# A change to a kernel

A Trainium2 kernel in raw Bass. Each change is traced through the code before it is run; then its result is given, and at the end why.

## The inputs

From the reference program:

~~~python
D_MODEL = 1024
BATCH = 1
SEQ = 256
DEPTH = 1
LA_HEADS = 4
LA_DK = 128
LA_DV = 128
LA_QK = LA_HEADS * LA_DK
LA_V = LA_HEADS * LA_DV
CONV_K = 4
CHUNK = 64
DIFF_HEADS = 4
DIFF_DH = 64
DIFF_DV = 2 * DIFF_DH
DIFF_QK = DIFF_HEADS * 2 * DIFF_DH
DIFF_V = DIFF_HEADS * DIFF_DV
Q_BLOCK = 128
NUM_BUCKETS = 32
MAX_DISTANCE = 128
D_MIX = LA_V + DIFF_V
SPLIT_SIZES = [3 * LA_QK if False else 2 * LA_QK + LA_V, LA_V, LA_HEADS, LA_HEADS, DIFF_QK, DIFF_QK, DIFF_V]
SPLIT_IDX = [int(s) for s in np.cumsum(SPLIT_SIZES)[:-1]]
IN_DIM = int(sum(SPLIT_SIZES))
LA_CONV_DIM = 2 * LA_QK + LA_V
D_FF = -(-(8 * D_MODEL // 3) // 256) * 256
NORM_EPS = 1e-6
LEFT_CHUNKS = 8
BAND = (LEFT_CHUNKS + 1) * CHUNK
N_HEADS = 8
HEAD_DIM = 64
D_ATTN = N_HEADS * HEAD_DIM
D_CONV = 512
CONV_K_2 = 31
MAX_REL = 128
D_FF_2 = 2816
FFN_CONV_K = 3
EPS = 1e-6
NEG_INF = -1e30
IN_WIDTHS = (D_ATTN, D_ATTN, D_ATTN, D_CONV, D_CONV, D_MODEL, D_MODEL)
_drawn_inputs = setup_inputs
def setup_inputs(seed=0):
    out = dict(first_inputs(seed))
    for name, value in second_inputs(seed + 1).items():
        if name != "x":
            out[name + "_2"] = value
    return out
def setup_inputs(seed=0):
    import zlib
    import numpy as np
    out = dict(_drawn_inputs(seed))
    spreads = {}
    factors = {'lambda_k1': 23.064,
     'lambda_q2': 27.836,
     'lambda_k2': 47.149,
     'b_ada_2': 3.566,
     'b_in_2': 8.0,
     'b_dw_conv_2': 8.0,
     'b_conv_ln_2': 23.326,
     'b_conv_o_2': 8.0,
     'b_dw_ffn_2': 8.0,
     'lambda_q1': 8.0}
    for name, (base, spread) in spreads.items():
        noise = np.random.default_rng([zlib.crc32(name.encode()), seed]).standard_normal(out[name].shape)
        drawn = base * np.exp(spread * noise) if base else spread * noise
        out[name] = __import__('jax').numpy.asarray(drawn.astype(out[name].dtype))
    for name, factor in factors.items():
        out[name] = (out[name] * factor).astype(out[name].dtype)
    return out
~~~

## The kernel

This version passes the check below. Parts that the changes do not touch are left out, as marked.

~~~python
import math
from contextlib import ExitStack
import numpy as np
import concourse.bass as bass
from concourse import mybir
F32 = mybir.dt.float32
F32R = mybir.dt.float32r
ALU = mybir.AluOpType
ACT = mybir.ActivationFunctionType
AX = mybir.AxisListType
D = 1024
T = 256
KT = 8
FT = 22
EPS = 1e-6
NEG = -1e30
def stream():
    units = []
    units += [("s", "w_in", f) for f in range(8)]
    units += [("v", "w_in_v", u) for u in range(4)]
    units += [("s", "w_in_qk", f) for n in range(4) for f in (n, n + 4)]
    units += [("s", "w_in", f) for f in range(8, 12)]
# ... lines 23 to 31 left out
    units = out
    def ffn(up, down, extra):
        out = []
        for j in range(FT):
            for x in [("s", up, j), ("s", up, FT + j)] + ([("m", down, j - 1)] if 0 < j <= FT - 4 else []):
                out.append(x)
                if j > 1 and extra and (len(out) % 3 or j > 16):
                    out.append(extra.pop(0))
        assert not extra
        return out + [("m", down, j) for j in range(FT - 4, FT)]
# ... lines 42 to 52 left out
COLS = [
# ... lines 54 to 58 left out
COL = {}
NCOL = 0
# ... lines 61 to 63 left out
CONST = ["ident", "tri", "blk", "ones", "m0", "m1", "m2", "m3", "m4", "m5"]
class Queues:
    def __init__(self):
        self.q = {e: [] for e in ("pe", "dve", "act", "pool", "sp")}
        self.n = {}
    def add(self, eng, fn, *waits, sem=None, inc=1):
        sem = sem or eng
        if inc:
            self.n[sem] = self.n.get(sem, 0) + inc
        self.q[eng].append((waits, fn, sem, inc))
        return (sem, self.n.get(sem, 0))
# ... lines 75 to 89 left out
def _flat(x):
    for y in x:
        if y is None:
            continue
        if isinstance(y, tuple) and len(y) == 2 and isinstance(y[0], str):
            yield y
        else:
            yield from _flat(y)
def bc(ap, n):
    return ap.unsqueeze(2).to_broadcast([ap.shape[0], ap.shape[1], n])
def rep(ap, n):
    return ap.unsqueeze(1).to_broadcast([ap.shape[0], n, ap.shape[1]])
def program(nc, x_d, w_d, cols_d, const_d, bias1_d, bias2_d, rows_d, out_d):
    units = stream()
    NU = len(units)
    RAW, HL, LEAD = 6, 5, 3
    Q = Queues()
    add = Q.add
    with ExitStack() as ctx:
        def sb(name, shape, dt=F32):
            return ctx.enter_context(nc.sbuf_tensor(name, shape, dt))
# ... lines 111 to 113 left out
        X = sb("X", [128, 2, 1024])
        XN = sb("XN", [128, 2, 1024])
        hh = sb("hh", [128, KT, T], F32R)
        hl = sb("hl", [128, KT, T], F32R)
        mh = sb("mh", [128, KT, T], F32R)
        ml = sb("ml", [128, KT, T], F32R)
        fh = sb("fh", [128, 4, T], F32R)
        fl = sb("fl", [128, 4, T], F32R)
# ... lines 122 to 126 left out
        NAR = 19968
        arena = sb("arena", [128, NAR])
        banks = [ctx.enter_context(nc.psum_tensor(f"bank{i}", [128, 512], F32)) for i in range(8)]
        def K(name):
            return const[:, CONST.index(name), :]
        def col(name, i=0, n=1):
            return cols[:, COL[name] + i:COL[name] + i + n]
        small_at = [0]
        def tiny(n):
            a = small_at[0]
            small_at[0] += n
            assert small_at[0] <= 512
            return small[:, a:a + n]
        def region(start, *shape):
            n = int(np.prod(shape))
            assert start + n <= NAR, (start, n)
            v = arena[:, start:start + n]
            if len(shape) == 2:
                v = v.rearrange("p (a b) -> p a b", a=shape[0])
            if len(shape) == 3:
                v = v.rearrange("p (a b c) -> p a b c", a=shape[0], b=shape[1])
            return v
        def pe(fn, *w, inc=1):
            return add("pe", fn, *w, inc=inc)
        def dve(fn, *w, inc=1):
            return add("dve", fn, *w, inc=inc)
        def act(fn, *w, inc=1):
            return add("act", fn, *w, inc=inc)
        def pool(fn, *w, inc=1):
            return add("pool", fn, *w, inc=inc)
        def tt(e, out, a, b, op, *w):
            return add(e, lambda g: g.tensor_tensor(out, a, b, op), *w)
        def ts(e, out, a, s1, op0, *w, s2=None, op1=ALU.bypass):
            return add(e, lambda g: g.tensor_scalar(out, a, s1, s2, op0, op1), *w)
        def stt(out, a, s, b, op0, op1, *w):
            return dve(lambda g: g.scalar_tensor_tensor(out=out, in0=a, scalar=s, in1=b, op0=op0, op1=op1), *w)
        def af(out, a, func, *w, scale=1.0, bias=None, accum=None):
            kw = {}
            if bias is not None:
                kw["bias"] = bias
            if accum is not None:
                kw["accum_out"] = accum
            return act(lambda g: g.activation(out, a, func, scale=scale, **kw), *w)
        def mm(out, lhsT, rhs, *w, start=True, stop=True, inc=0):
            return pe(lambda g: g.matmul(out, lhsT, rhs, start=start, stop=stop), *w, inc=inc)
        def tr(out, a, *w, inc=0):
            return pe(lambda g: g.transpose(out, a, K("ident")), *w, inc=inc)
        freed = [None] * 8
        side = [[4, 5, 6, 7], 0]
        held = set()
        def take(hold=False):
            while side[0][side[1] % len(side[0])] in held:
                side[1] += 1
            b = side[0][side[1] % len(side[0])]
            side[1] += 1
            if hold:
                held.add(b)
            return b
        slot_dma = {}
        raw_read = {}
        def load_unit(i):
            s = i % RAW
            slot_dma[i] = add("sp", lambda g: g.dma_start(raw[:, s, :], w_d[i, :, :]), raw_read.get(i - RAW),
                              sem=f"raw{s}", inc=16)
        def load(eng, sem, dst, src, *w):
            return add(eng, lambda g: g.dma_start(dst, src), *w, sem=sem, inc=16)
        t_x = [load("sp", f"x{b}", X[:, b, :], x_d[b * 128:(b + 1) * 128, :]) for b in range(2)]
# ... lines 194 to 236 left out
        def need(i, lead=LEAD):
            last = mm_units[min(order[i] + lead, len(mm_units) - 1)]
            while prepared[0] <= last:
                prepare(prepared[0])
                prepared[0] += 1
        next_unit = [0]
        def unit(kind, name, idx, lead=LEAD):
            while units[next_unit[0]][0] == "a":
                next_unit[0] += 1
            i = next_unit[0]
            assert units[i] == (kind, name, idx), (units[i], kind, name, idx)
            next_unit[0] += 1
            need(i, lead)
            return i
        def stat(i, out, rh, rl, tiles, base, w_act, *w, tok=slice(0, T)):
            s = slots[i]
            n = len(tiles)
            for m, k in enumerate(tiles):
                a = (base + m) * 128
                mm(out, whi[:, s, a:a + 128], rh[:, k, tok], hi_done[i], w_act(k), *w, start=(m == 0), stop=False)
                mm(out, whi[:, s, a:a + 128], rl[:, k, tok], start=False, stop=False)
                t = mm(out, wlo[:, s, a:a + 128], rh[:, k, tok], lo_done[i], start=False, stop=(m == n - 1),
                       inc=int(m == n - 1))
                if m == n // 2 - 1:
                    yield
            return t
        def run_all(gen):
            while True:
                try:
                    next(gen)
                except StopIteration as e:
                    return e.value
        def moving(i, outs, lh, ll, k, a, first, last, halves, w_act, *w, blocks=(0, 1), each=None):
            s = slots[i]
            for b in blocks:
                for half in range(halves):
                    c = a + 512 * half
                    o = outs[b][half]
                    t0 = slice(b * 128, (b + 1) * 128)
                    ww = [x for x in w] if first else []
                    mm(o, lh[:, k, t0], whi[:, s, c:c + 512], hi_done[i], w_act, *ww, start=first, stop=False)
                    mm(o, lh[:, k, t0], wlo[:, s, c:c + 512], lo_done[i], start=False, stop=False)
                    t = mm(o, ll[:, k, t0], whi[:, s, c:c + 512], start=False, stop=last,
                           inc=int(last or (b == blocks[-1] and half == halves - 1)))
                    if each is not None:
                        each[b, half] = t
            return t
        pw, de = tiny(16), tiny(1)
        t_pw = [pool(lambda g: g.memset(pw, -0.5)), pool(lambda g: g.memset(de, EPS))]
        xn_free = [None]
        ftmp = region(17920, 2, 4, 128)
        ftmp_free = [None, None]
        def rstd(b, srcs, t_in, r, ss):
            t = [af(XN[:, b, 512 * half:512 * half + 512], srcs[half], ACT.Square, t_in[half], xn_free[0],
                    scale=1.0 / 32, accum=ss[:, 2 * b + half:2 * b + half + 1]) for half in range(2)]
            rb = r[:, b:b + 1]
            t1 = stt(rb, ss[:, 2 * b:2 * b + 1], ss[:, 2 * b + 1:2 * b + 2], de, ALU.add, ALU.add, t, t_pw)
            return tt("pool", rb, rb, pw[:, 0:1], ALU.pow, t1, t_pw), t
        class Norm:
            def __init__(self, scale, bias=None, t_scale=None, h_free=None):
                self.scale, self.bias, self.t_scale, self.h_free = scale, bias, t_scale, h_free
                self.r, self.ss = tiny(2), tiny(4)
                self.h, self.tn = {}, {}
            def rows(self, b, t_in):
                r = self.r[:, b:b + 1]
                t_r, t_sq = rstd(b, [X[:, b, 0:512], X[:, b, 512:1024]], t_in, self.r, self.ss)
                self.tn[b] = [ts("dve", XN[:, b, 0:512], X[:, b, 0:512], r, ALU.mult, t_r, t_in, t_sq),
                              af(XN[:, b, 512:1024], X[:, b, 512:1024], ACT.Copy, t_r, t_in, t_sq, scale=r)]
            def turn(self, b):
                tok = slice(b * 128, b * 128 + 128)
                for g in range(2):
                    bank = take()
# ... lines 309 to 314 left out
                    if self.bias is None:
                        t = tt("dve", full, p, bc(self.scale[:, 4 * g:4 * g + 4], 128), ALU.mult, t_ps, self.t_scale,
                               ftmp_free[g])
                    else:
                        for n in range(4):
                            k = 4 * g + n
                            t = ts("dve", full[:, n, :], p[:, n, :], self.scale[:, k:k + 1], ALU.mult, t_ps,
                                   self.t_scale, ftmp_free[g], s2=self.bias[:, k:k + 1], op1=ALU.add)
                    freed[bank] = t
                    hi, lo = hh[:, 4 * g:4 * g + 4, tok], hl[:, 4 * g:4 * g + 4, tok]
                    t1 = af(hi, full, ACT.Copy, t, self.h_free)
                    t2 = tt("dve", lo, full, hi.bitcast(F32), ALU.subtract, t1, t, self.h_free)
                    ftmp_free[g] = [t1, t2]
                    self.h[g, b] = [t1, t2]
                xn_turned[b] = t_ps
                xn_free[0] = list(xn_turned)
            def both(self, k):
                return [self.h[k // 4, 0], self.h[k // 4, 1]]
        xn_turned = [None, None]
        def first_four(norm, name, fs):
            norm.turn(1)
            return [run_all(pair(name, fs[n:n + 2], hh, hl, norm.both)) for n in (0, 2)]
        def last_four(norm, name, ks, lh, ll, idx, toks, block_x):
            ids = [unit("m", name, k, lead=0) for k in ks]
            need(ids[3], lead=1)
            each = {}
            for b in range(2):
                for n, k in enumerate(ks):
                    t = moving(ids[n], A, lh, ll, idx(k), 0, False, n == 3, 2, toks(k), blocks=(b,), each=each)
                    if b == 1:
                        unit_read[ids[n]] = t
                        if n < 2:
                            need(ids[3], lead=2 + n)
                        if n == 2 and norm is not None:
                            norm.turn(0)
                x = block_x(b, [each[b, 0], each[b, 1]])
                if norm is not None:
                    norm.rows(b, x)
            return t
        def turns(*args):
            gens, pattern = list(args[:-1]), args[-1]
            while any(g is not None for g in gens):
                for n in pattern:
                    if gens[n] is not None and next(gens[n], "end") == "end":
                        gens[n] = None
        csilu = tiny(8)
        main_bank = [0]
        A, acc = [[None, None], [None, None]], []
        def accumulate_in(first):
            acc[:] = range(first, first + 4)
            for n in range(4):
                A[n // 2][n % 2] = banks[first + n][:, :]
        acc_freed = lambda: [freed[n] for n in acc]
        accumulate_in(0)
        side[0] = [4, 5, 6, 7, 2, 3]
        norm = Norm(col("attn_norm", 0, 8), t_scale=[t_cols])
        norm.rows(0, [t_x[0]] * 2)
        norm.rows(1, [t_x[1]] * 2)
        norm.turn(0)
        t_wbh = af(wbh[:, :], col("w_ba", 0, 64), ACT.Copy, t_cols)
        t_wbl = tt("dve", wbl[:, :], col("w_ba", 0, 64), wbh[:, :].bitcast(F32), ALU.subtract, t_wbh)
        t_csilu = af(csilu, col("c", 0, 8), ACT.Silu, t_cols)
        Qf, Kf = region(0, 4, T), region(1024, 4, T)
        Vf = region(18944, 4, T)
        qkv = [region(256 * f if f < 8 else 18944 + 256 * (f - 8), T) for f in range(12)]
        Zf = region(3072, 4, T)
        qd, kd = region(4096, 4, T), region(5120, 4, T)
        vd = region(6144, 2, 512)
        DT = region(7168, 2, 4, 128)
        LT = region(8192, 2, 4, 128)
        AT = region(9216, 2, 4, 128)
# ... lines 386 to 388 left out
        MT = region(13312, 2, 4, 128)
        B1 = region(14336, 4, 256)
        SM = region(15360, 4, 256)
        PT = region(16384, 2, 256)
# ... lines 393 to 398 left out
        U_ = vb
        t_b1 = load("act", "bias1", B1, bias1_d[:, :, :])
        t_qkv = {}
        def conv_pair(ps, f, t_ps, bank):
            done, c0 = [], []
            for n in range(2):
                p, o = ps[:, n * 256:n * 256 + 256], qkv[f + n]
                c0.append(af(o, p, ACT.Copy, t_ps, scale=col("conv", 4 * (f + n) + 3)))
            for j in range(3):
                nxt = []
                for n in range(2):
                    o = qkv[f + n]
                    nxt.append(stt(o[:, j + 1:T], ps[:, n * 256:n * 256 + T - j - 1], col("conv", 4 * (f + n) + 2 - j),
                                   o[:, j + 1:T], ALU.mult, ALU.add, c0))
                c0 = nxt
            freed[bank] = [c0]
            for n in range(2):
                o = qkv[f + n]
                t_qkv[f + n] = af(o, o, ACT.Silu, c0)
        def pair(name, fs, rh, rl, t_act):
            bank = main_bank[0] % 2
            main_bank[0] += 1
            for n, f in enumerate(fs):
                i = unit("s", name, f)
                t = yield from stat(i, banks[bank][:, n * 256:n * 256 + 256], rh, rl, range(8), 0, t_act,
                                    freed[bank] if n == 0 else None)
                unit_read[i] = t
                if n == 0:
                    yield
            return bank, t
# ... lines 429 to 431 left out
        for f in (4, 6):
            bank, t = run_all(pair("w_in", (f, f + 1), hh, hl, norm.both))
            conv_pair(banks[bank], f, t, bank)
        t_b1m = pool(lambda g: g.affine_select(out=B1, in_=B1, compare_op=ALU.is_ge, fill=NEG, base=128,
                                               pattern=[[0, 4], [-1, 256]], channel_multiplier=1), t_b1)
        side[0] = [4, 5, 6, 7]
# ... lines 438 to 449 left out
        st = {}
        v3 = lambda p: p[:, :].rearrange("p (h c) -> p h c", h=4)
        rd_free = [None, None]
        def row_bcast(b, val, mask, n, *w):
            r = Rd[:, n % 2, :, :]
            t = tt("pool", r, rep(mask, 4), bc(val[:, 4 * b:4 * b + 4], 128), ALU.mult, w, rd_free[n % 2])
            k = take()
            t = mm(banks[k][:, :], K("ones"), r, t, freed[k], inc=1)
            rd_free[n % 2] = t
            return k, t
        def moving_v(name):
            for u in range(4):
                i = unit("v", name, u)
                for n in range(2):
                    k = 2 * u + n
                    t = moving(i, [[banks[2][:, :]], [banks[3][:, :]]], hh, hl, k, 512 * n, k == 0, k == 7, 1,
                               hT_all, freed[2], freed[3])
                    if n == 0:
                        yield
                unit_read[i] = t
                yield
            return t
        def main1():
            t = yield from moving_v("w_in_v")
            t1 = af(vd[:, 0, :], banks[2][:, :], ACT.Copy, t)
            t2 = af(vd[:, 1, :], banks[3][:, :], ACT.Copy, t)
            freed[2], freed[3] = t1, t2
            st["vd"] = [t1, t2]
            for n in range(4):
                bank, t = yield from pair("w_in_qk", (n, n + 4), hh, hl, norm.both)
                t1 = af(qd[:, n, :], banks[bank][:, 0:256], ACT.Copy, t, scale=0.125)
                t2 = af(kd[:, n, :], banks[bank][:, 256:512], ACT.Copy, t)
                freed[bank] = [t1, t2]
                st["qd", n] = [t1, t2]
                yield
            for f in (8, 10):
                bank, t = yield from pair("w_in", (f, f + 1), hh, hl, norm.both)
                conv_pair(banks[bank], f, t, bank)
                yield
            for n in range(0, 4, 2):
                bank, t = yield from pair("w_in_z", (n, n + 1), hh, hl, norm.both)
                o = region(3072, 2, 512)[:, n // 2, :]
                t1 = af(o, banks[bank][:, :], ACT.Silu, t)
                freed[bank] = t1
                st["z", n // 2] = t1
                yield
            st["h_read"] = t
            while "od_done" not in st:
                yield
            for n, k in enumerate((4, 5, 6, 7)):
                i = unit("m", "w_out", k)
                t = moving(i, A, mh, ml, k, 0, n == 0, False, 2, st["mix", k], acc_freed())
                unit_read[i] = t
                yield
        def delta():
# ... lines 505 to 572 left out
            t_kv = []
            def turned(src, f):
                for b in range(2):
                    k = take()
# ... lines 577 to 593 left out
            def mask(lev, b):
                tM[b] = tt("pool", MT[:, b, :, :], LT[:, b, :, :], rep(K(f"m{lev}"), 4), ALU.mult, t_lt[b], m_read[b])
# ... lines 596 to 632 left out
            for lev in range(6):
# ... lines 634 to 637 left out
                for b in range(2):
# ... lines 639 to 646 left out
                    if lev == 0:
                        tT[b] = tt("dve", Tm[:, b, :, :], I4, p, ALU.subtract, t, t_at[b])
                        freed[k] = tT[b]
                    else:
                        ty = af(Ym[:, b, :, :], p, ACT.Copy, t, y_read[b])
                        freed[k] = ty
# ... lines 653 to 673 left out
                yield
            while 11 not in t_qkv:
                yield
            turned(Vf, 8)
# ... lines 678 to 693 left out
            S = region(18944, 2, 4, 128)
            tS = None
            oT = region(13312, 4, T)
            t_o = []
            s_read = [None, None]
            for i in range(4):
                b, o = i // 2, 64 * (i % 2)
                rows = slice(o, o + 64)
                Sc, Sn = S[:, i % 2, :, :], S[:, (i + 1) % 2, :, :]
                vn = U_[rows, b, :, :]
                tv = tu[b]
                if i:
# ... lines 706 to 711 left out
                    if i < 3:
                        tg_ = tt("pool", Sn, Sc, bc(egl[:, 4 * i:4 * i + 4], 128), ALU.mult, tS, t_egl,
                                 s_read[(i + 1) % 2])
                yield
                if i < 3:
                    k = take()
                    p = v3(banks[k])
                    for h in range(4):
                        t = mm(p[:, h, :], kdec[rows, b, h, :], U_[rows, b, h, :], tv, freed[k], inc=int(h == 3))
                    if i:
                        tSn = tt("dve", Sn, Sn, p, ALU.add, t, tg_)
                    else:
                        tSn = af(Sn, p, ACT.Copy, t)
                    freed[k] = tSn
                k = take()
                p = banks[k][:, 0:256].rearrange("p (h c) -> p h c", h=4)
                for h in range(4):
                    if i:
                        mm(p[:, h, :], Sc[:, h, :], Qf[:, h, 128 * b + o:128 * b + o + 64], t_qg, tS, freed[k],
                           start=True, stop=False)
                    t = mm(p[:, h, :], U_[rows, b, h, :], AT[rows, b, h, rows], t_at[b], tv, freed[k],
                           start=(i == 0), stop=True, inc=int(h == 3))
                s_read[i % 2] = t
                t1 = af(oT[:, :, 64 * i:64 * i + 64], p, ACT.Copy, t, m_read)
                freed[k] = t1
                t_o.append(t1)
                if i < 3:
                    tS = tSn
                yield
            st["oT"] = (oT, t_o)
        def row_stats(src, t_src, sq, eps, large):
            k = take()
            for n in range(2):
                v, o = src[:, 2 * n:2 * n + 2, :], sq[:, 2 * n:2 * n + 2, :]
                if not large:
                    t_q = tt("dve" if n else "pool", o, v, v, ALU.mult, t_src, st["od"])
                else:
                    t_q = ts("dve", o, v, 2.0 ** 64, ALU.min, t_src, s2=-2.0 ** 64, op1=ALU.max)
                    t_q = stt(o, o, 2.0 ** -16, o, ALU.mult, ALU.mult, t_q)
                for h in (2 * n, 2 * n + 1):
                    for b in range(2):
                        c = 4 * b + h
                        t = mm(banks[k][:, c:c + 1], sq[:, h, 128 * b:128 * b + 128], K("ones")[:, 0:1], t_q, freed[k],
                               inc=1)
            r, fits = tiny(8), tiny(8)
            t1 = ts("dve", r, banks[k][:, 0:8], 1.0 / 128, ALU.mult, t, s2=eps * (2.0 ** -16 if large else 1.0),
                    op1=ALU.add)
            t2 = None
            if large:
                t2 = ts("dve", fits, banks[k][:, 0:8], 2.0 ** 112, ALU.is_lt, t, s2=2.0 ** -8, op1=ALU.mult)
            freed[k] = [t1, t2]
            t1 = tt("pool", r, r, pw[:, 0:8], ALU.pow, t1, t_pw)
            if large:
                t1 = tt("dve", r, r, fits, ALU.mult, t1, t2)
            return r, t1
        lam = tiny(4)
        t_l = tt("dve", lam[:, 0:2], col("lam", 0, 2), col("lam", 2, 2), ALU.mult, t_cols)
        k = take()
        t_l = mm(banks[k][:, 0:2], K("ones"), lam[:, 0:2], t_l, t_const, freed[k], inc=1)
        t_l = af(lam[:, 0:2], banks[k][:, 0:2], ACT.Exp, t_l)
        freed[k] = t_l
        t_l = tt("dve", lam[:, 2:3], lam[:, 1:2], lam[:, 0:1], ALU.subtract, t_l)
        lam_init = 0.8 - 0.6 * math.exp(-0.3 * 0)
        t_lam = ts("dve", lam[:, 3:4], lam[:, 2:3], -lam_init, ALU.add, t_l)
        sm_cnt = [0]
        def softmax2(S2, lhs, rhs, bias, nk, w_in, w_bias, s_free):
            ks = [take(), take()]
            t = [mm(banks[ks[m]][:, 0:nk], lhs[m], rhs[m], w_in, freed[ks[m]], inc=1) for m in range(2)]
            z = sm_cnt[0] % 4
            sm_cnt[0] += 1
            mx, sm = smx[:, 4 * z:4 * z + 2], smx[:, 4 * z + 2:4 * z + 4]
            tm = []
            for m in range(2):
                tm.append(dve(lambda g, m=m: g.tensor_tensor_reduce(
                    out=S2[:, m, 0:nk], in0=banks[ks[m]][:, 0:nk], in1=bias[m], scale=1.0, scalar=-3e38,
                    op0=ALU.add, op1=ALU.max, accum_out=mx[:, m:m + 1]), t[m], w_bias, s_free, smx_free[z]))
            freed[ks[0]], freed[ks[1]] = tm
            tn = ts("dve", mx, mx, -1.0, ALU.mult, tm)
            te = [af(S2[:, m, 0:nk], S2[:, m, 0:nk], ACT.Exp, tn, tm, bias=mx[:, m:m + 1], accum=sm[:, m:m + 1])
                  for m in range(2)]
            tr_ = dve(lambda g: g.reciprocal(sm, sm), te)
            return sm, te, tr_, z
        smx = tiny(16)
        smx_free = [None] * 4
        def attention1():
            s_free, pt_free, t_od, work = [None] * 2, [None] * 2, [], {}
            ko = None
            def scores(n):
                h, qb = n // 2, n % 2
                S2 = SM[:, 2 * (n % 2):2 * (n % 2) + 2, :]
                nk = 128 * (qb + 1)
                q0 = slice(128 * qb, 128 * qb + 128)
                lhs = [qd[64 * m:64 * m + 64, h, q0] for m in range(2)]
                rhs = [kd[64 * m:64 * m + 64, h, 0:nk] for m in range(2)]
                bias = [B1[:, h, 256 - nk:256]] * 2
                sm, te, t_r, z = softmax2(S2, lhs, rhs, bias, nk, st["qd", h], t_b1m, s_free[n % 2])
                t1 = tt("dve", sm[:, 1:2], sm[:, 1:2], lam[:, 3:4], ALU.mult, t_r, t_lam)
                t2 = af(S2[:, 1, 0:nk], S2[:, 1, 0:nk], ACT.Copy, t1, te, scale=sm[:, 1:2])
                t3 = stt(S2[:, 0, 0:nk], S2[:, 0, 0:nk], sm[:, 0:1], S2[:, 1, 0:nk], ALU.mult, ALU.add, t2, te)
                smx_free[z] = [t2, t3]
                work[n] = t3
            def turn(n):
                S2 = SM[:, 2 * (n % 2):2 * (n % 2) + 2, :]
                nb = n % 2 + 1
                k = take()
                for kb in range(nb):
                    t = tr(banks[k][:, kb * 128:kb * 128 + 128], S2[:, 0, kb * 128:kb * 128 + 128], work[n], t_const,
                           freed[k], inc=int(kb == nb - 1))
                s_free[n % 2] = t
                t4 = af(PT[:, n % 2, 0:128 * nb], banks[k][:, 0:128 * nb], ACT.Copy, t, pt_free[n % 2])
                freed[k] = t4
                work[n] = t4
            def values(n):
                h, qb = n // 2, n % 2
                P = PT[:, n % 2, :]
                for kb in range(qb + 1):
                    t = mm(banks[ko][:, qb * 128:qb * 128 + 128], vd[:, kb, h * 128:h * 128 + 128],
                           P[:, kb * 128:kb * 128 + 128], work[n], st["vd"], freed[ko],
                           start=(kb == 0), stop=(kb == qb), inc=int(kb == qb))
                pt_free[n % 2] = t
                return t
            for n in range(9):
                if n < 8:
                    while ("qd", n // 2) not in st:
                        yield
                    scores(n)
                yield
                if n:
                    turn(n - 1)
                    yield
                    if n % 2:
                        ko = take(hold=True)
                    t = values(n - 1)
                    if n % 2 == 0:
                        t5 = af(odT[:, (n - 1) // 2, :], banks[ko][:, 0:256], ACT.Copy, t)
                        freed[ko] = t5
                        held.discard(ko)
                        t_od.append(t5)
                    yield
            st["od"] = t_od
        def finish_head(src, t_src, r, t_r, wcol, mul, t_mul, base):
            for b in range(2):
                v = src[:, :, 128 * b:128 * b + 128]
                hi, lo = mh[:, base:base + 4, 128 * b:128 * b + 128], ml[:, base:base + 4, 128 * b:128 * b + 128]
                k, t = row_bcast(b, r, K("ident"), b, t_r)
                ta = tt("dve", v, v, v3(banks[k]), ALU.mult, t, t_src)
                freed[k] = ta
                if mul is not None:
                    tb = stt(v, v, wcol, mul[:, :, 128 * b:128 * b + 128], ALU.mult, ALU.mult, ta, t_mul)
                else:
                    tb = ts("dve", v, v, wcol, ALU.mult, ta, s2=1.0 - lam_init, op1=ALU.mult)
                t1 = af(hi, v, ACT.Copy, tb)
                t2 = tt("dve", lo, v, hi.bitcast(F32), ALU.subtract, t1, tb)
                for h in range(4):
                    st.setdefault(("mix", base + h), []).append([t1, t2])
        def side_od():
            yield from attention1()
            r, t_r = row_stats(odT, st["od"], region(4096, 4, T), 1e-5, True)
            yield
            finish_head(odT, st["od"], r, t_r, col("diff_norm"), None, None, 4)
            st["od_done"] = True
        share[0] = ()
        turns(main1(), delta(), side_od(), (0, 1, 2, 0, 2, 1))
        side[0] = [6, 7]
        oT, t_o = st["oT"]
        r, t_r = row_stats(oT, t_o, region(5120, 4, T), 1e-6, False)
        def add_block(b, t):
            tx = []
            for half in range(2):
                c = slice(512 * half, 512 * half + 512)
                tx.append(tt("dve", X[:, b, c], X[:, b, c], A[b][half], ALU.add, t[half]))
                freed[acc[2 * b + half]] = tx[half]
            return tx
        modc = tiny(32)
        def mod_cols(parts, at, accs):
            k = take()
            for n in range(16):
                t = mm(banks[k][:, n:n + 1], ada_at[parts[n // 8]][:, (n % 8) * 128:(n % 8) * 128 + 128],
                       K("ones")[:, 0:1], [acc_done[p] for p in parts], freed[k], inc=int(n == 15))
            t1 = tt("dve", modc[:, at:at + 16], banks[k][:, 0:16], col("b_ada", at, 16), ALU.add, t)
            freed[k] = t1
            return t, t1
        t, t_m1 = mod_cols((0, 1), 0, None)
        xn_free[0] = t
        finish_head(oT, t_o, r, t_r, col("la_norm"), Zf, [st["z", 0], st["z", 1]], 0)
        sc1, sc2 = tiny(8), tiny(8)
        t_s1 = stt(sc1, modc[:, 8:16], 1.0, col("g_pre_mix", 0, 8), ALU.add, ALU.mult, t_m1)
        norm = Norm(col("ffn_norm", 0, 8), h_free=st["h_read"])
        t = last_four(norm, "w_out", (0, 1, 2, 3), mh, ml, lambda k: k, lambda k: st["mix", k], add_block)
        arena_free[0] = [t]
        accumulate_in(2)
        sil = region(18944, 2, T)
        f_read, t_f = {}, {}
        def ffn(up, down, norm, glu, first, norm_next, block_x):
            t_f.clear()
            def down_unit(j):
                i = unit("m", down, j)
                t = moving(i, A, fh, fl, j % 4, 0, j == 0, False, 2, t_f[j], acc_freed())
                unit_read[i] = t
                f_read[j] = t
            for j in range(FT):
                bank, t = first[j] if j < 2 else run_all(pair(up, (j, FT + j), hh, hl, norm.both))
                t_f[j] = glu(j, bank, t, f_read.get(j - 4))
                if 0 < j <= FT - 4:
                    down_unit(j - 1)
            if norm_next is not None:
                norm_next.h_free = t
            return last_four(norm_next, down, range(FT - 4, FT), fh, fl, lambda j: j % 4, lambda j: t_f[j], block_x)
        def split_f(j, src, t, free):
            t1 = af(fh[:, j % 4, :], src, ACT.Copy, t, free)
            t2 = tt("dve", fl[:, j % 4, :], src, fh[:, j % 4, :].bitcast(F32), ALU.subtract, t1, t, free)
            return [t1, t2]
        sil_free = [None, None]
        def silu_mul(j, bank, t, free):
            p = banks[bank]
            s = sil[:, j % 2, :]
            t1 = af(s, p[:, 0:256], ACT.Silu, t, sil_free[j % 2], arena_free[0])
            t2 = tt("dve", s, s, p[:, 256:512], ALU.mult, t1)
            freed[bank] = t2
            r = split_f(j, s, t2, free)
            sil_free[j % 2] = r
            return r
        FW, GPM, GPF = region(8192, 1024), region(9216, 1024), region(10240, 1024)
        BV = region(11264, 512)
        GTB = region(6144, 2048)
        NROW = 1024 * 3 + 512 + 2048
        ROWS = region(8192, 3584)
        t_rows = load("act", "rows", ROWS, rows_d[0:1, 0:3584].broadcast_to([128, 3584]), arena_free[0])
        t_gtb = load("act", "gtb", GTB, rows_d[0:1, 3584:NROW].broadcast_to([128, 2048]), arena_free[0])
        B2 = region(15872, 8, 256)
        t_b2 = load("act", "bias2", B2, bias2_d[:, :, :], arena_free[0])
        rf, ssf = tiny(2), tiny(4)
        def final_norm_block(b, t):
            tx = add_block(b, t)
            t_r, t_sq = rstd(b, [X[:, b, 0:512], X[:, b, 512:1024]], tx, rf, ssf)
            return [stt(X[:, b, c:c + 512], X[:, b, c:c + 512], rf[:, b:b + 1], FW[:, c:c + 512], ALU.mult, ALU.mult,
                        t_r, t_rows, t_sq) for c in (0, 512)]
        share[0] = (0,)
        first = first_four(norm, "w_gate_up", (0, FT, 1, FT + 1))
        norm2 = Norm(sc1, bias=modc[:, 0:8], t_scale=[t_s1, t_m1])
        ffn("w_gate_up", "w_down", norm, silu_mul, first, norm2, final_norm_block)
        f_read.clear()
        def modulation():
            t, t_m2 = mod_cols((3, 4), 16, None)
            t_s2 = stt(sc2, modc[:, 24:32], 1.0, col("g_pre_ffn", 0, 8), ALU.add, ALU.mult, t_m2)
            t_gt = []
            for n in range(4):
                k = take()
                c = 512 * (n % 2)
                t = mm(banks[k][:, :], K("ones"), ada_at[2 if n < 2 else 5][:, c:c + 512], acc_done[2], acc_done[5],
                       freed[k], inc=1)
                o = GTB[:, 512 * n:512 * n + 512]
                t1 = tt("dve", o, o, banks[k][:, :], ALU.add, t, t_gtb)
                freed[k] = t1
                gp = (GPM if n < 2 else GPF)[:, c:c + 512]
                t_gt.append(tt("pool", o, o, gp, ALU.mult, t1, t_rows))
            return t, [t_s2, t_m2], t_gt
        ada_free, t_s2, t_gt = modulation()
        norm = norm2
# ... lines 971 to 980 left out
        cv = XN[:, 1, :].rearrange("p (m c) -> p m c", m=4)
        t_pad = pool(lambda g: g.memset(ug[:, :, 0:30], 0.0), ada_free)
        hb = tiny(20)
        bq = tiny(4)
        bq_tok = ts("dve", bq, col("b_in", 0, 4), 0.125, ALU.mult, t_cols)
        hb_tok = ts("dve", hb, col("b_in", 16, 20), 0.5, ALU.mult, t_cols)
        def glu(n, bank, t):
            p = banks[bank]
            s = sgb[:, n % 2, :]
            t1 = af(s, p[:, 256:512], ACT.Tanh, t, st.get(("u", n - 2)), hb_tok, ada_free, scale=0.5,
                    bias=hb[:, n:n + 1])
            t2 = ts("dve", s, s, 0.5, ALU.mult, t1, s2=0.5, op1=ALU.add)
            st["u", n] = stt(ug[:, n, 30:286], p[:, 0:256], col("b_in", 12 + n), s, ALU.add, ALU.mult, t2, t1, t_pad)
            freed[bank] = st["u", n]
        def main2a():
# ... lines 996 to 999 left out
            for n in range(4):
# ... lines 1001 to 1009 left out
                t1 = af(q2[:, n, :], p[:, 0:256], ACT.Identity, t, ada_free, bq_tok, scale=0.125, bias=bq[:, n:n + 1])
                t2 = af(k2[:, n, :], p[:, 256:512], ACT.Identity, t, ada_free, bias=col("b_in", n + 4))
                st["q2", n] = [t1, t2]
                freed[bank] = [t1, t2]
# ... lines 1014 to 1069 left out
        def attention2():
# ... lines 1071 to 1098 left out
            def values(n):
                hp, qb = n // 2, n % 2
                P = PT2[:, n % 2, :]
                for m in range(2):
                    for kb in range(qb + 1):
                        c = (m * (qb + 1) + kb) * 128
                        h = 2 * hp + m
                        t = mm(banks[ko][64 * m:64 * m + 64, qb * 128:qb * 128 + 128],
                               v2_[:, kb, h * 64:h * 64 + 64], P[:, c:c + 128], work[n], st["v2"], freed[ko],
                               start=(kb == 0), stop=(kb == qb), inc=int(m == 1 and kb == qb))
                pt_free[n % 2] = t
                return t
            for n in range(9):
                if n < 8:
                    while ("q2", n // 2) not in st or "v2" not in st:
                        yield
                    scores(n)
                yield
                if n:
# ... lines 1118 to 1122 left out
                    if n % 2 == 0:
# ... lines 1124 to 1126 left out
                        held.discard(ko)
                        t1 = af(fh[:, hp, :], o2[:, hp, :], ACT.Copy, t5)
                        t2 = tt("dve", fl[:, hp, :], o2[:, hp, :], fh[:, hp, :].bitcast(F32), ALU.subtract, t1, t5)
                        st["o2", hp] = [t1, t2]
                    yield
        t_b2m = pool(lambda g: g.memset(B2[0:64, :, 192:256], NEG), t_b2)
        PT2 = region(18688, 2, 512)
        for n, (bank, t) in enumerate(first):
# ... lines 1135 to 1137 left out
        share[0] = (0,)
        def four(name, rh, rl, toks, evac):
            for u in range(4):
                bank = main_bank[0] % 2
                main_bank[0] += 1
                i = unit("p", name, u)
                for n in range(2):
                    t = run_all(stat(i, banks[bank][:, n * 256:n * 256 + 256], rh, rl, range(4), 4 * n, toks,
                                     freed[bank] if n == 0 else None))
                unit_read[i] = t
                freed[bank] = evac(u, banks[bank], t)
            return t
        def evac_cb(u, p, t):
            for n in range(2):
                f = 2 * u + n
                t1 = stt(gbt[:, f, :], p[:, n * 256:n * 256 + 256], col("b_conv_o", f), gbt[:, f, :], ALU.add,
                         ALU.mult, t, st["g", f])
                st["cb", f] = t1
            return t1
        def evac_y(u, p, t):
            for n in range(2):
                f = 2 * u + n
                t1 = tt("dve", gat[:, f, :], p[:, n * 256:n * 256 + 256], gat[:, f, :], ALU.mult, t, st["g", f])
                t2 = tt("dve", gat[:, f, :], gat[:, f, :], gbt[:, f, :], ALU.add, t1, st["cb", f])
                t3 = af(mh[:, f, :], gat[:, f, :], ACT.Copy, t2, u2_read)
                t4 = tt("dve", ml[:, f, :], gat[:, f, :], mh[:, f, :].bitcast(F32), ALU.subtract, t3, t2)
                st["y", f] = [t3, t4]
            return t1
        u2_read = four("w_conv_o_2", mh, ml, lambda f: st["u2", f], evac_cb)
        t_a = four("w_attn_o_2", fh, fl, lambda f: st["o2", f], evac_y)
        for j in range(-4, 0):
            f_read[j] = t_a
        for k in range(4):
            i = unit("m", "w_mix_o_2", k)
            t = moving(i, A, mh, ml, k, 0, k == 0, False, 2, st["y", k], acc_freed())
            unit_read[i] = t
        def gated(n):
            ss, r = tiny(4), tiny(2)
            def block_x(b, t):
                t_r, t_sq = rstd(b, A[b], t, r, ss)
                tx, t4 = [], []
                for half in range(2):
                    c = slice(512 * half, 512 * half + 512)
                    g = GTB[:, 1024 * n + 512 * half:1024 * n + 512 * half + 512]
                    t4.append(stt(XN[:, b, c], A[b][half], r[:, b:b + 1], g, ALU.mult, ALU.mult, t_r, t_gt, t_sq))
                    freed[acc[2 * b + half]] = t4[half]
                for half in range(2):
                    c = slice(512 * half, 512 * half + 512)
                    tx.append(tt("dve", X[:, b, c], X[:, b, c], XN[:, b, c], ALU.add, t4[half]))
                xn_turned[b] = tx
                xn_free[0] = list(xn_turned)
                return tx
            return block_x
        side[0] = [6, 7]
        norm = Norm(sc2, bias=modc[:, 16:24], t_scale=t_s2, h_free=st["h_read"])
        xn_free[0] = None
        last_four(norm, "w_mix_o_2", (4, 5, 6, 7), mh, ml, lambda k: k, lambda k: st["y", k], gated(0))
        fc = region(0, 2, 512)
        fc_free = [None, None]
        def gelu_mul(j, bank, t, free):
            ps = banks[bank]
            c = fc[:, j % 2, :]
            t1 = []
            for n, f in enumerate((j, FT + j)):
                p, o = ps[:, n * 256:n * 256 + 256], c[:, n * 256:n * 256 + 256]
                t1.append(af(o, p, ACT.Identity, t, fc_free[j % 2], scale=col("dwf", 3 * f + 2), bias=col("b_dwf", f)))
            for s in (1, 2):
                nxt = []
                for n, f in enumerate((j, FT + j)):
                    p, o = ps[:, n * 256:n * 256 + 256], c[:, n * 256:n * 256 + 256]
                    nxt.append(stt(o[:, s:T], p[:, 0:T - s], col("dwf", 3 * f + 2 - s), o[:, s:T], ALU.mult, ALU.add,
                                   t1))
                t1 = nxt
            freed[bank] = t1
            t2 = af(c[:, 256:512], c[:, 256:512], ACT.Gelu_apprx_tanh, t1)
            t3 = tt("dve", c[:, 0:256], c[:, 0:256], c[:, 256:512], ALU.mult, t2, t1)
            r = split_f(j, c[:, 0:256], t3, free)
            fc_free[j % 2] = r
            return r
        first = first_four(norm, "w_up_2", (0, FT, 1, FT + 1))
        t_out = []
        last = gated(1)
        def out_block(b, t):
            for half, tx in enumerate(last(b, t)):
                c = slice(512 * half, 512 * half + 512)
                t_out.append(add("sp", lambda g, c=c: g.dma_start(out_d[b * 128:(b + 1) * 128, c], X[:, b, c]), tx,
                                 sem=f"out{b}{half}", inc=16))
        ffn("w_up_2", "w_down_2", norm, gelu_mul, first, None, out_block)
        add("sp", None, t_out, inc=0)
        sems = {name: ctx.enter_context(nc.semaphore(f"s_{name}")) for name in Q.n}
        block = ctx.enter_context(nc.Block())
        @block.sync
        def _(g):
            Q.run("sp", g, sems)
        @block.tensor
        def _(g):
            Q.run("pe", g, sems)
        @block.vector
        def _(g):
            Q.run("dve", g, sems)
        @block.scalar
        def _(g):
            Q.run("act", g, sems)
        @block.gpsimd
        def _(g):
            Q.run("pool", g, sems)
def _bucket():
    n = np.arange(256)
    large = 16 + (np.log(np.maximum(n, 1) / 16.0) / math.log(128 / 16) * 16 + 1e-9).astype(np.int64)
    return np.where(n < 16, n, np.minimum(large, 31))
def _constants():
    i = np.arange(128)
    s, c = i[:, None], i[None, :]
    same = lambda n: s // n == c // n
    out = [s == c, same(64) & (s <= c), same(64), np.ones((128, 128), bool)]
    for lev in range(6):
        h = 2 ** lev
        out.append(same(2 * h) & (s % (2 * h) < h) & (c % (2 * h) >= h))
    return np.ascontiguousarray(np.stack(out, 1).astype(np.float32))
def _stream_arrays(w):
    first, second = w["w_in"], w["w_in_2"]
    mats = {
        "w_in": first[:, 0:1536], "w_in_z": first[:, 1536:2048], "w_in_qk": first[:, 2056:3080],
        "w_in_v": first[:, 3080:3592], "w_out": w["w_out"], "w_gate_up": w["w_gate_up"], "w_down": w["w_down"],
        "w_in_2": second, "w_in_2v": second[:, 1024:1536], "w_conv_o_2": w["w_conv_o_2"],
        "w_attn_o_2": w["w_attn_o_2"], "w_mix_o_2": w["w_mix_o_2"], "w_up_2": w["w_up_2"],
        "w_down_2": w["w_down_2"],
    }
    units = stream()
    out = np.empty((len(units), 128, 1024), np.float32)
    for i, u in enumerate(units):
# ... lines 1269 to 1278 left out
        elif kind == "m":
            o[:] = m[n * 128:(n + 1) * 128]
        else:
            o.reshape(128, 2, 4, 128)[:] = m[:, n * 256:(n + 1) * 256].reshape(4, 128, 2, 128).transpose(1, 2, 0, 3)
    return out
def kernel(**inputs):
    import concourse.bacc as _bacc
    from concourse.bass_utils import run_bass_kernel_spmd as _run
    a = {k: np.asarray(v) for k, v in inputs.items()}
    one = {k: (v[0] if v.ndim > 1 and v.shape[0] == 1 else v) for k, v in a.items()}
    def c(v):
        return v.reshape(-1, 128).T
    def taps(v):
        k, n = v.shape
        return v.reshape(k, n // 128, 128).transpose(2, 1, 0).reshape(128, -1)
    def everywhere(v):
        return np.broadcast_to(v.reshape(1, -1), (128, v.size))
# ... lines 1296 to 1323 left out
    args = [nc.dram_tensor(n, v.shape, mybir.dt.from_np(v.dtype), kind="ExternalInput").ap()
            for n, v in arrays.items()]
    args.append(nc.dram_tensor("out_dram", (T, D), F32, kind="ExternalOutput").ap())
# ... lines 1327 to 1330 left out
~~~

## The check

Each version is built for the chip and then run in the instruction-level simulator with its race detector on. The run must end, and the outputs must be finite and agree with the reference within bounds. A version can fail by a data race, a semaphore race, a deadlock, NaN or inf, wrong values, a read of memory that it has not written, or a refusal by the build. The simulator fills memory that was never written with NaN and refuses most reads of bytes that still belong to an earlier tile.

## Change 1, to the kernel above

~~~diff
--- before.py
+++ after.py
@@ -340,7 +340,7 @@
             each = {}
             for b in range(2):
                 for n, k in enumerate(ks):
-                    t = moving(ids[n], A, lh, ll, idx(k), 0, False, n == 3, 2, toks(k), blocks=(b,), each=each)
+                    t = moving(ids[n], A, lh, ll, idx(k), 0, False, n == 3, 2, toks(k, b), blocks=(b,), each=each)
                     if b == 1:
                         unit_read[ids[n]] = t
                         if n < 2:
@@ -737,32 +737,41 @@
                 t_o.append(t1)
                 if i < 3:
                     tS = tSn
+                if i == 1:
+                    while ("z", 1) not in st:
+                        yield
+                    r0, t_r0 = row_stats(oT, t_o, region(2048, 4, T), 1e-6, False, (0,))
+                if i == 2:
+                    finish_head(oT, t_o[:2], r0, t_r0, col("la_norm"), Zf, [st["z", 0], st["z", 1]], 0, (0,))
                 yield
             st["oT"] = (oT, t_o)
-        def row_stats(src, t_src, sq, eps, large):
+        def row_stats(src, t_src, sq, eps, large, blocks=(0, 1)):
             k = take()
+            c0, c1 = 4 * blocks[0], 4 * blocks[-1] + 4
+            tok = slice(128 * blocks[0], 128 * blocks[-1] + 128)
             for n in range(2):
-                v, o = src[:, 2 * n:2 * n + 2, :], sq[:, 2 * n:2 * n + 2, :]
+                v, o = src[:, 2 * n:2 * n + 2, tok], sq[:, 2 * n:2 * n + 2, tok]
                 if not large:
-                    t_q = tt("dve" if n else "pool", o, v, v, ALU.mult, t_src, st["od"])
+                    t_q = tt("dve", o, v, v, ALU.mult, t_src)
                 else:
                     t_q = ts("dve", o, v, 2.0 ** 64, ALU.min, t_src, s2=-2.0 ** 64, op1=ALU.max)
                     t_q = stt(o, o, 2.0 ** -16, o, ALU.mult, ALU.mult, t_q)
                 for h in (2 * n, 2 * n + 1):
-                    for b in range(2):
+                    for b in blocks:
                         c = 4 * b + h
                         t = mm(banks[k][:, c:c + 1], sq[:, h, 128 * b:128 * b + 128], K("ones")[:, 0:1], t_q, freed[k],
                                inc=1)
             r, fits = tiny(8), tiny(8)
-            t1 = ts("dve", r, banks[k][:, 0:8], 1.0 / 128, ALU.mult, t, s2=eps * (2.0 ** -16 if large else 1.0),
+            rc, fc_ = r[:, c0:c1], fits[:, c0:c1]
+            t1 = ts("dve", rc, banks[k][:, c0:c1], 1.0 / 128, ALU.mult, t, s2=eps * (2.0 ** -16 if large else 1.0),
                     op1=ALU.add)
             t2 = None
             if large:
-                t2 = ts("dve", fits, banks[k][:, 0:8], 2.0 ** 112, ALU.is_lt, t, s2=2.0 ** -8, op1=ALU.mult)
+                t2 = ts("dve", fc_, banks[k][:, c0:c1], 2.0 ** 112, ALU.is_lt, t, s2=2.0 ** -8, op1=ALU.mult)
             freed[k] = [t1, t2]
-            t1 = tt("pool", r, r, pw[:, 0:8], ALU.pow, t1, t_pw)
+            t1 = tt("pool", rc, rc, pw[:, 0:c1 - c0], ALU.pow, t1, t_pw)
             if large:
-                t1 = tt("dve", r, r, fits, ALU.mult, t1, t2)
+                t1 = tt("dve", rc, rc, fc_, ALU.mult, t1, t2)
             return r, t1
         lam = tiny(4)
         t_l = tt("dve", lam[:, 0:2], col("lam", 0, 2), col("lam", 2, 2), ALU.mult, t_cols)
@@ -849,8 +858,8 @@
                         t_od.append(t5)
                     yield
             st["od"] = t_od
-        def finish_head(src, t_src, r, t_r, wcol, mul, t_mul, base):
-            for b in range(2):
+        def finish_head(src, t_src, r, t_r, wcol, mul, t_mul, base, blocks=(0, 1)):
+            for b in blocks:
                 v = src[:, :, 128 * b:128 * b + 128]
                 hi, lo = mh[:, base:base + 4, 128 * b:128 * b + 128], ml[:, base:base + 4, 128 * b:128 * b + 128]
                 k, t = row_bcast(b, r, K("ident"), b, t_r)
@@ -874,7 +883,7 @@
         turns(main1(), delta(), side_od(), (0, 1, 2, 0, 2, 1))
         side[0] = [6, 7]
         oT, t_o = st["oT"]
-        r, t_r = row_stats(oT, t_o, region(5120, 4, T), 1e-6, False)
+        r, t_r = row_stats(oT, t_o, region(2048, 4, T), 1e-6, False, (1,))
         def add_block(b, t):
             tx = []
             for half in range(2):
@@ -893,11 +902,11 @@
             return t, t1
         t, t_m1 = mod_cols((0, 1), 0, None)
         xn_free[0] = t
-        finish_head(oT, t_o, r, t_r, col("la_norm"), Zf, [st["z", 0], st["z", 1]], 0)
+        finish_head(oT, t_o, r, t_r, col("la_norm"), Zf, [st["z", 0], st["z", 1]], 0, (1,))
         sc1, sc2 = tiny(8), tiny(8)
         t_s1 = stt(sc1, modc[:, 8:16], 1.0, col("g_pre_mix", 0, 8), ALU.add, ALU.mult, t_m1)
         norm = Norm(col("ffn_norm", 0, 8), h_free=st["h_read"])
-        t = last_four(norm, "w_out", (0, 1, 2, 3), mh, ml, lambda k: k, lambda k: st["mix", k], add_block)
+        t = last_four(norm, "w_out", (0, 1, 2, 3), mh, ml, lambda k: k, lambda k, b: st["mix", k][b], add_block)
         arena_free[0] = [t]
         accumulate_in(2)
         sil = region(18944, 2, T)
@@ -916,7 +925,7 @@
                     down_unit(j - 1)
             if norm_next is not None:
                 norm_next.h_free = t
-            return last_four(norm_next, down, range(FT - 4, FT), fh, fl, lambda j: j % 4, lambda j: t_f[j], block_x)
+            return last_four(norm_next, down, range(FT - 4, FT), fh, fl, lambda j: j % 4, lambda j, b: t_f[j], block_x)
         def split_f(j, src, t, free):
             t1 = af(fh[:, j % 4, :], src, ACT.Copy, t, free)
             t2 = tt("dve", fl[:, j % 4, :], src, fh[:, j % 4, :].bitcast(F32), ALU.subtract, t1, t, free)
@@ -1191,7 +1200,7 @@
         side[0] = [6, 7]
         norm = Norm(sc2, bias=modc[:, 16:24], t_scale=t_s2, h_free=st["h_read"])
         xn_free[0] = None
-        last_four(norm, "w_mix_o_2", (4, 5, 6, 7), mh, ml, lambda k: k, lambda k: st["y", k], gated(0))
+        last_four(norm, "w_mix_o_2", (4, 5, 6, 7), mh, ml, lambda k: k, lambda k, b: st["y", k], gated(0))
         fc = region(0, 2, 512)
         fc_free = [None, None]
         def gelu_mul(j, bank, t, free):
~~~

### Trace

1. Hunks in order.
   - `last_four`: `toks(k)` becomes `toks(k, b)`.
   - `delta`, chunk loop: at i == 1 it idles until `("z", 1)` exists, then calls `row_stats(oT, t_o, region(2048, 4, T), 1e-6, False, (0,))`. At i == 2 it calls `finish_head` with `t_o[:2]` and `(0,)`.
   - `row_stats`: gains `blocks`, columns `c0:c1` and token slice `tok`. Both squares go to DVE, and the `st["od"]` wait is gone.
   - `finish_head`: gains `blocks`.
   - After `turns`: `row_stats` and `finish_head` handle block 1 only, with scratch at 2048 instead of 5120.
   - Three `last_four` lambdas take `(k, b)`. The w_out one reads `st["mix", k][b]`.

2. `toks(k, b)`: are all callers converted? `last_four` is called with `w_out`, from `ffn` and with `w_mix_o_2`, and all three lambdas now take two arguments. For k = 0..3, `st["mix", k]` receives one `[t1, t2]` from the i == 2 call (block 0) and one from the call after `turns` (block 1). Index b therefore names the right block. Both entries exist when `last_four` builds its matmuls, so this closes.

3. Slices in `row_stats`. With blocks (0,), c0, c1 = 0, 4 and tok = 0:128; with (1,), c0, c1 = 4, 8 and tok = 128:256; with the default, 0, 8 and 0:256. The matmul columns c = 4b + h are 0..3, 4..7 and 0..7. `pw[:, 0:c1 - c0]` is 4 or 8 wide and matches `rc`. `row_bcast` reads `val[:, 4b:4b+4]`, exactly the part written. Pool touches only SBUF here (`rc`, `pw`), while DVE reads the PSUM bank. The operands are legal.

4. Does the generator idle forever at `while ("z", 1) not in st`? `main1` sets `st["z", 1]` before its own wait on `od_done`, and nothing before that needs the end of `delta`. The build-time loop ends.

5. Scratch at 2048. It spans 2048..3071, between `Kf` (ends at 2047) and `Zf` (starts at 3072). Some region definitions are left out, so whether another tile lives there cannot be read off. No verdict rests on it.

6. Removal of `st["od"]`. That wait protected the old scratch at 5120, which is `kd`, still read by the attention scores. The new scratch is not `kd`, so its removal is consistent. Scratch reuse between the two calls: block 0 writes columns 0:128 of each head and block 1 writes 128:256. These are disjoint.

7. What does the block 0 square wait on? The call passes `t_o` itself. Inside, the line is `tt("dve", o, v, v, ALU.mult, t_src)`. `tt` forwards `*w` to `add`, and `add` does `self.q[eng].append((waits, fn, sem, inc))`. The tuple `waits` holds a reference to the list. It is neither copied nor flattened in `add`; `_flat` can only be applied to stored waits later, on the path that `Queues.run` takes after the whole program has been traced.

8. Is that list changed after the call? Trips by hand:
   - i = 0: `t_o.append(t1)`, length 1.
   - i = 1: append, length 2; then `row_stats(oT, t_o, ...)` stores the reference in two DVE entries (n = 0 and n = 1).
   - i = 2: append, length 3.
   - i = 3: append, length 4.

   The name `t_o` is never rebound in between, and `st["oT"] = (oT, t_o)` is the same object. When waits are emitted, the two DVE squares carry all four ACT tokens, including those of chunks 2 and 3. In the earlier code the call came after the loop, when the list was final. The `finish_head` call passes `t_o[:2]`, a fresh list of two, and is unaffected.

9. Is the extra wait merely slow, or can it not be met? Follow the chunk 3 token backwards:
   - It belongs to `t1 = af(oT[:, :, 64 * i:64 * i + 64], p, ACT.Copy, t, m_read)` at i = 3.
   - Its `t` is a PE matmul following `mm(p[:, h, :], Sc[:, h, :], Qf[...], t_qg, tS, freed[k], ...)` at i = 3.
   - There `tS` is the `tSn` of i = 2: `tSn = tt("dve", Sn, Sn, p, ALU.add, t, tg_)`.

   That add is put on DVE during trip i = 2, after the squares put there in trip i = 1. The DVE queue is strict FIFO, and its block issues waits in program order. So DVE stands at the first square, waiting for an ACT count that needs the PE matmul of chunk 3. PE needs the DVE add of chunk 2, which is behind the waiting square.

10. Could another increment satisfy the ACT wait? All `af` entries increment the single `act` semaphore in queue order, so the count of chunk 3's copy is reached only after that copy completes. The ACT queue cannot pass it. If `run` keeps only the largest value per semaphore, that is still chunk 3's value. No bypass exists.

11. Other shared state, briefly. `row_bcast` uses `Rd` slot b with `rd_free`. `take()` skips the held bank, with three others available. The i == 2 `finish_head` rewrites `oT` columns 0:128 while chunk 2 writes 128:192, which are disjoint. These close on the printed lines.

12. Weighing. The unseen tenants of 2048..3071 leave a possible race, but that is not shown. The aliasing of `t_o` produces a cycle DVE → ACT → PE → DVE on every schedule, met in the first layer before any output. The one dependency is that stored waits are flattened after tracing, which the printed `add` supports because it stores them raw. The forecast is a deadlock.

Verdict before the run: it deadlocks (chance of passing: 6 in 100).

### Result

The version deadlocked.

~~~text
DeadlockException: Deadlock detected!
simulate(): machine quiescent with 21 timeline(s) still parked — deadlock:
  core 0 I-187: parked on SemWait { wait: SyncWait { sync_type: semaphore, id: 112, ant_name: Some("s_dve"), wait_mode: sem_ge_imm, wait_value: Some(223), wait_reg: None }, receive_overhead_ns: 0 }
  core 0 I-1880: parked on SemWait { wait: SyncWait { sync_type: semaphore, id: 112, ant_name: Some("s_dve"), wait_mode: sem_ge_imm, wait_value: Some(220), wait_reg: None }, receive_overhead_ns: 12 }
  core 0 I-6835: parked on SemWait { wait: SyncWait { sync_type: semaphore, id: 111, ant_name: Some("s_act"), wait_mode: sem_ge_imm, wait_value: Some(155), wait_reg: None }, receive_overhead_ns: 7 }
  core 0 I-8671: parked on SemWait { wait: SyncWait { sync_type: semaphore, id: 113, ant_name: Some("s_pe"), wait_mode: sem_ge_imm, wait_value: Some(174), wait_reg: None }, receive_overhead_ns: 8 }
[cut]
~~~

## Trying a fix

Steps 7 to 10 found it. The message, cut and naming no waiting engine, parks waits on `s_act` 155, `s_pe` 174 and `s_dve` 220 and 223, consistent with that cycle. The block 0 call must store only its two finished copies; `t_o[:2]` supplies a fresh list.

~~~diff
--- before.py
+++ after.py
@@ -741,5 +741,5 @@
                     while ("z", 1) not in st:
                         yield
-                    r0, t_r0 = row_stats(oT, t_o, region(2048, 4, T), 1e-6, False, (0,))
+                    r0, t_r0 = row_stats(oT, t_o[:2], region(2048, 4, T), 1e-6, False, (0,))
                 if i == 2:
                     finish_head(oT, t_o[:2], r0, t_r0, col("la_norm"), Zf, [st["z", 0], st["z", 1]], 0, (0,))
~~~

The two block 0 squares now wait only for the ACT copies of chunks 0 and 1, queued before them, so the DVE add of chunk 2 can follow. The block 1 call comes after the loop, when its list is final. No space is added. The hidden risk is another tenant of 2048 to 3071 among left-out regions, now unguarded by `st["od"]`; printed lines show none, so a pass is likely. Chance of passing: 80 in 100.

The patched version passed the check.

The run bears out the cause: with the copied list the program ends, agrees with the reference and shows no race in the simulator; the patched version was not run on a chip. The patch cures the fault and gives up nothing of the change, since block 0 is still normalised inside the loop. `add` could instead flatten its waits when it is called, which was not tried. The removal of the `st["od"]` wait was not tested alone.

## Why change 1 failed

A stored wait list that grows before it is read gives its entry the added waits too; it deadlocks where one of them depends on work queued behind that entry. A list that is final when it is stored, or a copy, rules this out. That follows from the kernel's `add`, which keeps the reference. Before the change the call stood after `turns`, when no trip was left to append. The Trainium skill's PSUM page states that the VectorE queue is strict FIFO, so the add cannot overtake the square. The waits are in the program, so a chip would hang too (not run).

The trace in hindsight. Steps 7 to 9 decided it, and they hold. Step 7 assumed that waits are flattened only after tracing; `run` is left out, and the cure by `t_o[:2]` alone confirms that the list was read late. Step 5 left the tenants of 2048..3071 open. The patched version keeps that region and passes, so the simulator finds no race there; nothing is settled for the chip. The same pass supports step 4, the build-time idle loop ending, and agrees with steps 3, 6 and 11.

To carry over. When a call that records waits moves inside the loop that appends to its token list, and the recorder stores references that are read later, check that it receives a copy holding only the tokens known then.
